# Per-slice readiness waits on the tensor engine for the first product after each pre-normalisation

A Trainium2 kernel in raw Bass, reviewed for correctness before it was run.

## The reference

~~~python
import math
import jax, jax.numpy as jnp
from jax import lax
import numpy as np
D_MODEL = 1024
BATCH = 1
SEQ = 256
DEPTH = 1
DEC_BATCH = 8
DEC_SEQ = 1
PAST_LEN = 2048
PAGE_SIZE = 128
N_HEADS = 16
QK_NOPE = 64
QK_ROPE = 32
QK_DIM = QK_NOPE + QK_ROPE
V_HEAD = 64
Q_LORA = 384
KV_LORA = 256
ROPE_THETA = 10000.0
CONV_CH = 1024
CONV_WIDTH = 31
CONV_BUF = CONV_WIDTH - 1
D_FF = 2816
N_BRANCH = 2
N_MOD = 9
Q_BLOCK = 128
EPS = 1e-6
IN_COLS = Q_LORA + KV_LORA + QK_ROPE + 2 * CONV_CH + N_BRANCH * D_MODEL
kernel_name = 'hybrid_mla_conformer_conv_macaron_step'
def _rmsnorm(x, g):
    xf = x.astype(jnp.float32)
    y = xf * lax.rsqrt(jnp.mean(xf * xf, axis=-1, keepdims=True) + EPS)
    return (y * g.astype(jnp.float32)).astype(x.dtype)
def _layernorm(x, g, b):
    xf = x.astype(jnp.float32)
    mu = jnp.mean(xf, axis=-1, keepdims=True)
    var = jnp.mean(jnp.square(xf - mu), axis=-1, keepdims=True)
    y = (xf - mu) * lax.rsqrt(var + EPS)
    return (y * g.astype(jnp.float32) + b.astype(jnp.float32)).astype(x.dtype)
def _modulate(xn, shift, scale):
    return xn * (1 + scale) + shift
def _swiglu(x, w_in, w_out):
    up, gt = jnp.split(x @ w_in, 2, axis=-1)
    return (jax.nn.silu(gt) * up) @ w_out
def _adaln(c, w_ada, b_ada):
    mod = jax.nn.silu(c) @ w_ada + b_ada
    return jnp.split(mod[:, None, :], N_MOD, axis=-1)
def _rope(x, pos):
    half = x.shape[-1] // 2
    inv = ROPE_THETA ** (-jnp.arange(half, dtype=jnp.float32) / half)
    ang = pos.astype(jnp.float32)[:, None] * inv[None, :]
    cos = jnp.cos(ang)[:, None, :]
    sin = jnp.sin(ang)[:, None, :]
    xf = x.astype(jnp.float32)
    x1, x2 = xf[..., :half], xf[..., half:]
    out = jnp.concatenate([x1 * cos - x2 * sin, x1 * sin + x2 * cos], axis=-1)
    return out.astype(x.dtype)
def _split_in(p):
    cuts = [Q_LORA, Q_LORA + KV_LORA, Q_LORA + KV_LORA + QK_ROPE,
            Q_LORA + KV_LORA + QK_ROPE + 2 * CONV_CH]
    return jnp.split(p, cuts, axis=-1)
def _mla_query(q_a, pos, g_q_lat, w_uq, g_q_head):
    q = jnp.einsum('btr,rhd->bthd', _rmsnorm(q_a, g_q_lat), w_uq)
    q = jnp.concatenate([q[..., :QK_NOPE], _rope(q[..., QK_NOPE:], pos)], axis=-1)
    return _rmsnorm(q, g_q_head)
def _mla_latent(kv_a, k_pe, pos, g_kv_lat):
    return _rmsnorm(kv_a, g_kv_lat), _rope(k_pe[:, :, None, :], pos)[:, :, 0, :]
def _mla_keys(kv_lat, k_rope, w_uk, g_k_head):
    k_nope = jnp.einsum('btl,lhd->bthd', kv_lat, w_uk)
    k_r = jnp.broadcast_to(k_rope[:, :, None, :], k_nope.shape[:-1] + (QK_ROPE,)).astype(k_nope.dtype)
    return _rmsnorm(jnp.concatenate([k_nope, k_r], axis=-1), g_k_head)
def _attn_prompt(q, kv_lat, k_rope, w_uk, w_uv, g_k_head):
    b, t = q.shape[0], q.shape[1]
    k = _mla_keys(kv_lat, k_rope, w_uk, g_k_head)
    v = jnp.einsum('btl,lhd->bthd', kv_lat, w_uv).astype(jnp.float32)
    n_blk = t // Q_BLOCK
    q_blocks = q.reshape(b, n_blk, Q_BLOCK, N_HEADS, QK_DIM).swapaxes(0, 1)
    q_pos = jnp.arange(t, dtype=jnp.int32).reshape(n_blk, Q_BLOCK)
    k_pos = jnp.arange(t, dtype=jnp.int32)
    scale = QK_DIM ** -0.5
    def one_block(args):
        qb, qp = args
        s = jnp.einsum('bqhd,bkhd->bhqk', qb, k).astype(jnp.float32) * scale
        s = jnp.where(k_pos[None, :] <= qp[:, None], s, -jnp.inf)
        p = jax.nn.softmax(s, axis=-1)
        return jnp.einsum('bhqk,bkhd->bqhd', p, v)
    o = lax.map(one_block, (q_blocks, q_pos))
    return o.swapaxes(0, 1).reshape(b, t, N_HEADS, V_HEAD).astype(q.dtype)
def _attn_sample(q, kv_new, kr_new, cache_kv, cache_kr, page_table, w_uk, w_uv, g_k_head):
    b, s = q.shape[0], q.shape[1]
    scale = QK_DIM ** -0.5
    qf = q.astype(jnp.float32)
    def absorb(carry, kv_blk, kr_blk, mask):
        m, l, acc = carry
        k = _mla_keys(kv_blk, kr_blk, w_uk, g_k_head).astype(jnp.float32)
        sc = jnp.einsum('bshd,bphd->bhsp', qf, k) * scale
        if mask is not None:
            sc = jnp.where(mask, sc, -jnp.inf)
        m_new = jnp.maximum(m, jnp.max(sc, axis=-1))
        corr = jnp.exp(m - m_new)
        p = jnp.exp(sc - m_new[..., None])
        l = l * corr + jnp.sum(p, axis=-1)
        acc = acc * corr[..., None] + jnp.einsum('bhsp,bpl->bhsl', p, kv_blk.astype(jnp.float32))
        return (m_new, l, acc)
    def page_step(carry, pages):
        return absorb(carry, cache_kv[pages], cache_kr[pages], None), None
    init = (jnp.full((b, N_HEADS, s), -jnp.inf, jnp.float32),
            jnp.zeros((b, N_HEADS, s), jnp.float32),
            jnp.zeros((b, N_HEADS, s, KV_LORA), jnp.float32))
    carry, _ = lax.scan(page_step, init, page_table.T)
    causal = jnp.arange(s)[None, :] <= jnp.arange(s)[:, None]
    m, l, acc = absorb(carry, kv_new, kr_new, causal[None, None])
    o_lat = acc / l[..., None]
    return jnp.einsum('bhsl,lhd->bshd', o_lat, w_uv.astype(jnp.float32)).astype(q.dtype)
def _conv_branch(glu_in, buf_prev, w_dw, b_dw, g_cn, b_cn, w_conv_out):
    za, zb = jnp.split(glu_in, 2, axis=-1)
    z = za * jax.nn.sigmoid(zb)
    buf = jnp.concatenate([buf_prev.astype(z.dtype), z], axis=1)
    y = lax.conv_general_dilated(buf, w_dw[:, None, :].astype(buf.dtype), window_strides=(1,),
                                 padding='VALID', dimension_numbers=('NWC', 'WIO', 'NWC'),
                                 feature_group_count=CONV_CH) + b_dw
    y = jax.nn.silu(_layernorm(y, g_cn, b_cn))
    return y @ w_conv_out, buf[:, -CONV_BUF:, :]
def _decoder_layer(x, c, pos, attn_fn, conv_buf, wts):
    sf1, cf1, gf1, sm, cm, gm, sf2, cf2, gf2 = _adaln(c, wts['w_ada'], wts['b_ada'])
    h = x + 0.5 * gf1 * _swiglu(_modulate(_rmsnorm(x, wts['g_norm_ffn1']), sf1, cf1),
                                wts['w_ffn1_in'], wts['w_ffn1_out'])
    u = _modulate(_rmsnorm(h, wts['g_norm_mix']), sm, cm)
    q_a, kv_a, k_pe, glu_in, gate_logits = _split_in(u @ wts['w_in'])
    q = _mla_query(q_a, pos, wts['g_q_lat'], wts['w_uq'], wts['g_q_head'])
    kv_lat, k_rope = _mla_latent(kv_a, k_pe, pos, wts['g_kv_lat'])
    o = attn_fn(q, kv_lat, k_rope)
    a_out = jnp.einsum('bthd,hdo->bto', o, wts['w_attn_out'])
    b_out, new_buf = _conv_branch(glu_in, conv_buf, wts['w_dw'], wts['b_dw'],
                                  wts['g_conv_norm'], wts['b_conv_norm'], wts['w_conv_out'])
    g_a, g_b = jnp.split(gate_logits, N_BRANCH, axis=-1)
    merged = jax.nn.sigmoid(g_a) * a_out + jax.nn.sigmoid(g_b) * b_out
    h = h + gm * (merged @ wts['w_out'])
    y = h + 0.5 * gf2 * _swiglu(_modulate(_rmsnorm(h, wts['g_norm_ffn2']), sf2, cf2),
                                wts['w_ffn2_in'], wts['w_ffn2_out'])
    return y, kv_lat, k_rope, new_buf
def setup_inputs(seed: int = 0) -> dict:
    key = jax.random.key(seed)
    ks = jax.random.split(key, 40)
    f32 = jnp.float32
    n_pages = PAST_LEN // PAGE_SIZE
    n_used = DEC_BATCH * n_pages
    n_pool = n_used + max(1, n_used // 4)
    def w(k, shape, fan_in, mult=1.0):
        return jax.random.normal(k, shape, f32) * (mult * fan_in ** -0.5)
    def gain(k, n):
        return 1.0 + 0.1 * jax.random.normal(k, (n,), f32)
    def bias(k, n):
        return 0.02 * jax.random.normal(k, (n,), f32)
    perm = jax.random.permutation(ks[7], n_pool)[:n_used]
    page_table = perm.reshape(DEC_BATCH, n_pages).astype(jnp.int32)
    return {
        'x_prompt': jax.random.normal(ks[0], (BATCH, SEQ, D_MODEL), f32),
        'x_sample': jax.random.normal(ks[1], (DEC_BATCH, DEC_SEQ, D_MODEL), f32),
        'c_prompt': jax.random.normal(ks[2], (BATCH, D_MODEL), f32),
        'c_sample': jax.random.normal(ks[3], (DEC_BATCH, D_MODEL), f32),
        'cache_kv_latent': jax.random.normal(ks[4], (n_pool, PAGE_SIZE, KV_LORA), f32),
        'cache_k_rope': jax.random.normal(ks[5], (n_pool, PAGE_SIZE, QK_ROPE), f32),
        'state_conv': 0.5 * jax.random.normal(ks[6], (DEC_BATCH, CONV_BUF, CONV_CH), f32),
        'page_table': page_table,
        'w_ada': w(ks[8], (D_MODEL, N_MOD * D_MODEL), D_MODEL, 0.5),
        'b_ada': bias(ks[9], N_MOD * D_MODEL),
        'g_norm_ffn1': gain(ks[10], D_MODEL),
        'w_ffn1_in': w(ks[11], (D_MODEL, 2 * D_FF), D_MODEL),
        'w_ffn1_out': w(ks[12], (D_FF, D_MODEL), D_FF),
        'g_norm_mix': gain(ks[13], D_MODEL),
        'w_in': w(ks[14], (D_MODEL, IN_COLS), D_MODEL),
        'g_q_lat': gain(ks[15], Q_LORA),
        'w_uq': w(ks[16], (Q_LORA, N_HEADS, QK_DIM), Q_LORA),
        'g_q_head': gain(ks[17], QK_DIM),
        'g_kv_lat': gain(ks[18], KV_LORA),
        'w_uk': w(ks[19], (KV_LORA, N_HEADS, QK_NOPE), KV_LORA),
        'w_uv': w(ks[20], (KV_LORA, N_HEADS, V_HEAD), KV_LORA),
        'g_k_head': gain(ks[21], QK_DIM),
        'w_attn_out': w(ks[22], (N_HEADS, V_HEAD, D_MODEL), N_HEADS * V_HEAD),
        'w_dw': w(ks[23], (CONV_WIDTH, CONV_CH), CONV_WIDTH),
        'b_dw': bias(ks[24], CONV_CH),
        'g_conv_norm': gain(ks[25], CONV_CH),
        'b_conv_norm': bias(ks[26], CONV_CH),
        'w_conv_out': w(ks[27], (CONV_CH, D_MODEL), CONV_CH),
        'w_out': w(ks[28], (D_MODEL, D_MODEL), D_MODEL),
        'g_norm_ffn2': gain(ks[29], D_MODEL),
        'w_ffn2_in': w(ks[30], (D_MODEL, 2 * D_FF), D_MODEL),
        'w_ffn2_out': w(ks[31], (D_FF, D_MODEL), D_FF),
    }
def reference(x_prompt, x_sample, c_prompt, c_sample, cache_kv_latent, cache_k_rope, state_conv,
              page_table, w_ada, b_ada, g_norm_ffn1, w_ffn1_in, w_ffn1_out, g_norm_mix, w_in,
              g_q_lat, w_uq, g_q_head, g_kv_lat, w_uk, w_uv, g_k_head, w_attn_out, w_dw, b_dw,
              g_conv_norm, b_conv_norm, w_conv_out, w_out, g_norm_ffn2, w_ffn2_in, w_ffn2_out):
    wts = dict(w_ada=w_ada, b_ada=b_ada, g_norm_ffn1=g_norm_ffn1, w_ffn1_in=w_ffn1_in,
               w_ffn1_out=w_ffn1_out, g_norm_mix=g_norm_mix, w_in=w_in, g_q_lat=g_q_lat,
               w_uq=w_uq, g_q_head=g_q_head, g_kv_lat=g_kv_lat, w_attn_out=w_attn_out,
               w_dw=w_dw, b_dw=b_dw, g_conv_norm=g_conv_norm, b_conv_norm=b_conv_norm,
               w_conv_out=w_conv_out, w_out=w_out, g_norm_ffn2=g_norm_ffn2,
               w_ffn2_in=w_ffn2_in, w_ffn2_out=w_ffn2_out)
    pos_prompt = jnp.arange(x_prompt.shape[1], dtype=jnp.int32)
    pos_sample = jnp.arange(x_sample.shape[1], dtype=jnp.int32) + PAST_LEN
    def attn_prompt(q, kv_lat, k_rope):
        return _attn_prompt(q, kv_lat, k_rope, w_uk, w_uv, g_k_head)
    def attn_sample(q, kv_lat, k_rope):
        return _attn_sample(q, kv_lat, k_rope, cache_kv_latent, cache_k_rope, page_table,
                            w_uk, w_uv, g_k_head)
    conv_zero = jnp.zeros((x_prompt.shape[0], CONV_BUF, CONV_CH), x_prompt.dtype)
    y_prompt, y_sample = x_prompt, x_sample
    for _ in range(DEPTH):
        y_prompt, kv_latent_prompt, k_rope_prompt, conv_state_prompt = _decoder_layer(
            y_prompt, c_prompt, pos_prompt, attn_prompt, conv_zero, wts)
        y_sample, kv_latent_sample, k_rope_sample, conv_state_sample = _decoder_layer(
            y_sample, c_sample, pos_sample, attn_sample, state_conv, wts)
    return (y_prompt, y_sample, kv_latent_prompt, k_rope_prompt, conv_state_prompt,
            kv_latent_sample, k_rope_sample, conv_state_sample)
_drawn_inputs = setup_inputs
def setup_inputs(seed=0):
    import zlib
    import numpy as np
    out = dict(_drawn_inputs(seed))
    spreads = {}
    factors = {'cache_kv_latent': 8.0,
     'cache_k_rope': 8.0,
     'g_norm_ffn1': 3.634,
     'g_q_lat': 8.0,
     'g_q_head': 8.0,
     'w_uk': 2.768,
     'g_k_head': 8.0,
     'b_dw': 8.0,
     'g_conv_norm': 4.616,
     'b_conv_norm': 38.804,
     'g_norm_ffn2': 3.858}
    for name, (base, spread) in spreads.items():
        noise = np.random.default_rng([zlib.crc32(name.encode()), seed]).standard_normal(out[name].shape)
        drawn = base * np.exp(spread * noise) if base else spread * noise
        out[name] = __import__('jax').numpy.asarray(drawn.astype(out[name].dtype))
    for name, factor in factors.items():
        out[name] = (out[name] * factor).astype(out[name].dtype)
    return out
~~~

## The kernel before

This version passed the check below.

Parts that the change does not touch are left out, as marked.

~~~python
from contextlib import ExitStack
import numpy as np
import concourse.bass as bass
from concourse import mybir
F32 = mybir.dt.float32
F32R = mybir.dt.float32r
I32 = mybir.dt.int32
ALU = mybir.AluOpType
ACT = mybir.ActivationFunctionType
AX_X = mybir.AxisListType.X
ds = bass.ds
P = 128
D = 1024
KT = D // P
SEQ = 256
NB = 8
T = SEQ + NB
NT = 3
TILES = [(0, 128), (128, 128), (256, NB)]
H = 16
NOPE, ROPE, VH = 64, 32, 64
QK = NOPE + ROPE
QL, KL = 384, 256
LAT = QL + KL + ROPE
LT = (QL + KL) // P
FF = 2816
FT = FF // P
CW = 31
PAST = 2048
PAGE = 128
NPG = PAST // PAGE
PAGES = NB * NPG
NMOD = 9
NS = 1 + NB
EPS = 1e-6
SCALE = QK ** -0.5
NEG = -1e30
SLOT = 1024
Q_ADA, Q_FFN1_IN, Q_FFN1_OUT, Q_QKV, Q_GLU, Q_UQV, Q_GATE, Q_AO, Q_CO, Q_WO, Q_FFN2_IN, Q_FFN2_OUT, Q_END = (
    0, 18, 29, 35, 37, 41, 43, 47, 49, 51, 53, 64, 70)
G_ADA, G_FFN1_IN, G_FFN1_OUT, G_GLU, G_GATE, G_AO, G_CO, G_WO, G_FFN2_IN, G_FFN2_OUT, G_END = (
    0, 36, 47, 51, 55, 63, 67, 71, 75, 86, 90)
SF1, CF1, GF1, SM, CM, GM, SF2, CF2, GF2 = range(NMOD)
V_ADA, V_G1, V_GM, V_G2, V_BDW, V_GCN, V_BCN, V_GQH, V_GKH, V_N = 0, 72, 80, 88, 96, 104, 112, 120, 121, 122
B_GQL, B_GKL, B_GQH, B_GKH, B_N = 0, 384, 640, 736, 832
C_ID, C_MASK, C_ROPE, C_NEW, C_N = 0, 128, 512, 704, 832
OUT_KTS = [(0, 4), (4, 8), (8, 12), (12, 16), (16, 19), (19, 22)]
def constants():
    c = np.zeros((P, C_N), np.float32)
    c[:, C_ID:C_ID + P] = np.eye(P, dtype=np.float32)
    tri = np.where(np.arange(P)[None, :] <= np.arange(P)[:, None], 0.0, NEG)
    c[:, C_MASK:C_MASK + P] = tri
    c[:, C_MASK + 2 * P:C_MASK + 3 * P] = tri
    half = ROPE // 2
    inv = np.float32(10000.0) ** (-np.arange(half, dtype=np.float32) / np.float32(half))
    for t, pos in enumerate([np.arange(128), np.arange(128, 256), np.full(128, PAST)]):
        ang = pos.astype(np.float32)[:, None] * inv.astype(np.float32)[None, :]
        o = C_ROPE + 64 * t
        c[:, o:o + 64] = np.concatenate([np.cos(ang), np.cos(ang), -np.sin(ang), np.sin(ang)], 1)
# ... lines 60 to 63 left out
class Own:
    def __init__(self, eng, sem):
        self.eng, self.sem, self.n, self.i, self.step = eng, sem, 0, None, 0
    def done(self, ins):
        ins.then_inc(self.sem, 1)
        self.n += 1
    def value(self):
        return self.n if self.i is None else self.i * self.step + self.n
    def wait(self):
        self.eng.wait_ge(self.sem, self.value())
    def loop(self, i, step):
        self.i, self.step, self.at = i, step, self.n
    def end(self, trips):
        assert self.n - self.at == self.step, (self.n - self.at, self.step)
        self.n, self.i = self.at + trips * self.step, None
def decoder_layer(nc, x, out):
    ctx = ExitStack()
    with ctx:
        def sem(name):
            return ctx.enter_context(nc.semaphore(name))
        base = [1152]
        def sb(name, shape, dt=F32, at=None):
            size = 4 * int(np.prod(shape[1:]))
            size = (size + 31) // 32 * 32
            if at is None:
                at = base[0]
                base[0] += size
# ... lines 91 to 94 left out
        wL = sb("wL", [P, 4, SLOT], F32R)
        uH = sb("uH", [P, KT, T], F32R)
        uL = sb("uL", [P, KT, T], F32R)
        h = sb("h", [P, KT, T])
        u = sb("u", [P, KT, T])
# ... lines 100 to 111 left out
        W = base[0]
# ... lines 113 to 120 left out
        Z = W + 25088
# ... lines 122 to 125 left out
        X = Z + 17088
# ... lines 127 to 175 left out
        S = sb("S", [P, 2, NPG + 1, H], at=o + 12288)
# ... lines 177 to 209 left out
        KEYS = [[(0, 336, 0, 0), (336, 656, 1, H), (656, 1040, 2, H)],
                [(16, 400, 0, 0), (400, 720, 1, 0), (720, 1056, 2, 0)]]
        SQUARES = [[(0, 2, H, 320, 0), (2, 3, H, 384, 640)], [(0, 1, 0, 384, 0), (1, 3, 0, 320, 384)]]
        SCORES = [(0, 0), (2, 320)]
        PS = ctx.enter_context(nc.psum_tensor("PS", [P, 8, 512], F32))
# ... lines 215 to 227 left out
        g_free = sem("g_free")
        sq_done, ssq_ps, root_done, un_done, uh_done, u_ready = map(
            sem, ["sq_done", "ssq_ps", "root_done", "un_done", "uh_done", "u_ready"])
        sg_done, prod_done, ah_done = sem("sg_done"), sem("prod_done"), sem("ah_done")
        lat_sq, lat_root, lat_ready = sem("lat_sq"), sem("lat_root"), sem("lat_ready")
        use_ps = sem("use_ps")
        use_act, use_dve = sem("use_act"), sem("use_dve")
        FILLED = {n: i + 1 for i, n in enumerate([0, 1, 2, 3, 4, 5, 6, 14, 15, 16, 17, 18])}
        BY_ACT = {n: i + 1 for i, n in enumerate([4, 5, 6, 7, 8, 9, 10, 11, 12, 13, 15, 17, 18])}
        BY_DVE = {n: i + 1 for i, n in enumerate([0, 1, 2, 3])}
# ... lines 238 to 267 left out
        def _(sp):
            def chunk(q, k, src, n_k, width, first=False):
                if not first:
                    sp.wait_ge(w_lo, 4 * q + k - 3)
                sp.dma_start(raw[:, k, 0:n_k * width].rearrange("p (k n) -> p k n", k=n_k), src
# ... lines 273 to 310 left out
            with sp.Fori(1, 18) as j:
                ada_quad(j, False)
            def ffn_in(q0, w):
                v = wview(w)
                with sp.Fori(0, FT // 2) as j:
                    for k in range(4):
                        col = (k // 2) * FF + 256 * j
                        chunk(q0 + j, k, v[:, 4 * (k % 2):4 * (k % 2) + 4, ds(col, 256)], 4, 256)
            def ffn_out(q0, w):
                v = wview(w)
                with sp.Fori(0, 2) as i:
                    for n in range(12):
                        k0, k1 = OUT_KTS[n % 6]
                        col = 512 * i + 256 * (n // 6)
                        chunk(q0 + 3 * i + n // 4, n % 4, v[:, k0:k1, ds(col, 256)], k1 - k0, 256)
            def pair_stage(q0, v, col0, pairs):
                with sp.Fori(0, pairs // 2) as i:
                    for n in range(4):
                        col = col0 + 512 * i + 256 * (n // 2)
                        chunk(q0 + i, n, v[:, 4 * (n % 2):4 * (n % 2) + 4, ds(col, 256)], 4, 256)
            ffn_in(Q_FFN1_IN, x["w_ffn1_in"])
            ffn_out(Q_FFN1_OUT, x["w_ffn1_out"])
            win = wview(x["w_in"])
# ... lines 334 to 368 left out
            def sample_pages(i, s, first):
                b = 2 * i + s
                for g in range(4):
                    if not first:
                        sp.wait_ge(pg_rel, 4 * b + g + 1)
                    for k in range(4):
# ... lines 375 to 391 left out
            pair_stage(Q_WO, wview(x["w_out"]), 0, 4)
            ffn_in(Q_FFN2_IN, x["w_ffn2_in"])
            ffn_out(Q_FFN2_OUT, x["w_ffn2_out"])
            for t, (t0, n) in enumerate(TILES):
# ... lines 396 to 417 left out
        def _(act):
# ... lines 419 to 450 left out
            def prenorm(n):
# ... lines 452 to 455 left out
                act.wait_ge(un_done, 9 * n + 1)
                f(uH[:, :, SEQ:T], u[:, :, SEQ:T], ACT.Copy).then_inc(uh_done, 1)
                shift = (SF1, SM, SF2)[n]
                for kt in range(KT):
                    act.wait_ge(un_done, 9 * n + kt + 2)
                    f(uH[:, kt, 0:SEQ], u[:, kt, 0:SEQ], ACT.Identity,
                      bias=mod[:, KT * shift + kt, 0:1]).then_inc(uh_done, 1)
            def gated_group(q, f0, func, halves):
                def go(j, b):
                    for k in range(4):
                        ahead(q + j, k)
# ... lines 467 to 469 left out
                    if halves:
                        for m in range(2):
                            act.wait_ge(prod_done, f0 + 2 * j + m + 3)
                            f(aH[:, ds(2 * j + m, 1), :].rearrange("p o n -> p (o n)"), a32[:, m, :], ACT.Copy
                              ).then_inc(ah_done, 1)
                return go
            def ffn_in(q0, g0, f0):
                go = gated_group(q0, f0, ACT.Silu, True)
                go(0, 4 * (g0 % 2))
                with act.Fori(0, 5) as i:
                    for n in range(2):
                        go(2 * i + 1 + n, 4 * ((g0 + 1 + n) % 2))
            def ffn_out(q0, last):
                for n in range(24):
                    if not (last and n >= 20):
                        k0, k1 = OUT_KTS[(n + 4) % 6]
                        ahead(q0 + n // 4, n % 4, 256 * (k1 - k0))
            act.wait_ge(x_sb, KT)
            prenorm(0)
            ffn_in(Q_FFN1_IN, G_FFN1_IN, 0)
            ffn_out(Q_FFN1_OUT, False)
            act.wait_ge(g_free, G_GLU + 2)
# ... lines 492 to 503 left out
            f(ss6[:, :], ss6[:, :], ACT.Sqrt, bias=epsc[:, :]).then_inc(lat_root, 1)
            go = gated_group(Q_GLU, 2 * (FT // 2), ACT.Sigmoid, False)
            with act.Fori(0, 2) as i:
                for n in range(2):
                    go(2 * i + n, 4 * ((G_GLU + n) % 2))
            filled(act, 0)
            for j in range(2):
# ... lines 511 to 616 left out
            def sequence(b, s, first=False, last=False):
                for n in range(NPG):
                    pg = NPG * b + n
                    if not (last and n == NPG - 1):
                        page_hi(pg + 1, (n + 1) % NPG)
                    if n == 1 and not first:
                        norm_roots(b - 1, 1 - s)
                    if n == 3 and not first:
                        probabilities(b - 1, 1 - s)
                    page_sq(pg, n, s, b)
# ... lines 627 to 670 left out
            with act.Fori(0, 2) as j:
                for m in range(2):
                    for k in range(2):
                        ahead(Q_CO + j, 2 * m + k)
                    act.wait_ge(mrg_done, 2 * j + m + 1)
                    f(uH[:, ds(4 * j + 2 * m, 2), :], mrg[:, ds(4 * j + 2 * m, 2), :], ACT.Copy).then_inc(mh_done, 1)
            with act.Fori(0, 2) as j:
                for k in range(4):
                    ahead(Q_WO + j, k)
            act.wait_ge(g_free, G_FFN2_IN + 2)
            prenorm(2)
            ffn_in(Q_FFN2_IN, G_FFN2_IN, FT + KT)
            ffn_out(Q_FFN2_OUT, True)
            for t in range(NT):
# ... lines 685 to 689 left out
        def _(dve):
# ... lines 691 to 721 left out
            for kt in range(KT):
                dve.wait_ge(x_ps, kt + 1)
                v.tensor_copy(h[:, kt, :], PS[:, 4 + kt % 4, 0:T]).then_inc(x_sb, 1)
            dve.wait_ge(g_free, G_FFN1_IN + 2)
            for n, (part, g) in enumerate(((CF1, V_G1), (CM, V_GM), (CF2, V_G2))):
                own.done(v.scalar_tensor_tensor(
                    out=amod[:, n, :, :], in0=mod[:, KT * part:KT * part + KT, :], scalar=1.0,
                    in1=vecT[:, g:g + KT].unsqueeze(2).to_broadcast([P, KT, NS]), op0=ALU.add, op1=ALU.mult))
            for part in (GF1, GF2):
                m = mod[:, KT * part:KT * part + KT, :]
                own.done(v.tensor_scalar(m, m, 0.5, None, ALU.mult))
            own.wait()
            def prenorm(n):
# ... lines 735 to 749 left out
                dve.wait_ge(uh_done, 9 * n + 1)
                v.tensor_tensor(uL[:, :, SEQ:T], us, uH[:, :, SEQ:T].bitcast(F32), ALU.subtract).then_inc(u_ready, 1)
                for kt in range(KT):
                    if kt + 1 < KT:
                        scaled(kt + 1)
                    dve.wait_ge(uh_done, 9 * n + kt + 2)
                    v.scalar_tensor_tensor(out=uL[:, kt, 0:SEQ], in0=u[:, kt, 0:SEQ],
                                           scalar=mod[:, shift + kt, 0:1], in1=uH[:, kt, 0:SEQ].bitcast(F32),
                                           op0=ALU.add, op1=ALU.subtract).then_inc(u_ready, 1)
            def ffn_in(q0, g0, f0, h0):
                def go(j, b):
                    for k in range(4):
                        ahead(q0 + j, k)
                    dve.wait_ge(g_free, g0 + j + 2)
                    for m in range(2):
                        dve.wait_ge(sg_done, f0 + 2 * j + m + 1)
# ... lines 766 to 773 left out
                    i_.then_inc(g_free, 1)
                go(0, 4 * (g0 % 2))
                with dve.Fori(0, 5) as i:
                    for n in range(2):
                        go(2 * i + 1 + n, 4 * ((g0 + 1 + n) % 2))
            def residual(m, b, gate, g):
                for n in range(2):
# ... lines 781 to 789 left out
                v.tensor_tensor(hs, hs, tmp8[:, :, :], ALU.add).then_inc(g_free, 1)
            def ffn_out(q0, g0, gate, last):
                for n in range(24):
                    if not (last and n >= 20):
                        k0, k1 = OUT_KTS[(n + 4) % 6]
                        ahead(q0 + n // 4, n % 4, 256 * (k1 - k0))
                    if n % 6 == 5:
                        dve.wait_ge(w_used, 4 * q0 + n + 1)
                        residual(2 * (n // 6), 4 * ((g0 + n // 6) % 2), KT * gate, g0 + n // 6)
            dve.sem_inc(ah_done, 2)
            prenorm(0)
            ffn_in(Q_FFN1_IN, G_FFN1_IN, 0, 0)
            ffn_out(Q_FFN1_OUT, G_FFN1_OUT, GF1, False)
            prenorm(1)
# ... lines 804 to 868 left out
            own.wait()
            own.done(v.tensor_scalar(gqkb[:, :], gqkb[:, :], SCALE, None, ALU.mult))
            v.tensor_scalar(gqk[:, :], gqk[:, :], SCALE, None, ALU.mult).then_inc(rest_sb, 1)
            def head_norm(i, tok3, n, scale_tok=True):
                dve.wait_ge(tok_ss, i + 1)
# ... lines 874 to 953 left out
            for hd in range(H):
# ... lines 955 to 959 left out
                own.wait()
                v.tensor_scalar(pS[:, s, 0:128], pS[:, s, 0:128], rl[:, s, 0:1], None, ALU.mult)
                v.tensor_scalar(pS[:, s, 128:384], pS[:, s, 128:384], rl[:, s, 1:2], None, ALU.mult
                                ).then_inc(pn_done, 1)
                if hd >= 2 and hd % 2 == 0:
                    dve.wait_ge(pv_ps, hd)
                    v.tensor_copy(oT[:, hd // 2 - 1, 0:SEQ], PS[:, 4 + (hd // 2 - 1) % 2, 0:SEQ]).then_inc(o_sb, 1)
            dve.wait_ge(pv_ps, H)
            v.tensor_copy(oT[:, H // 2 - 1, 0:SEQ], PS[:, 4 + (H // 2 - 1) % 2, 0:SEQ]).then_inc(o_sb, 1)
            def page_lo(pg, n, b, s, first):
                dve.wait_ge(kTH_done, pg + 1)
                if n % 4 == 1:
                    own.wait()
                    own.done(v.tensor_copy(Srope[:, s, n - 1:n + 3, :],
                                           PS[:, 0, 384:448].rearrange("p (j h) -> p j h", h=H)))
                if n == 6 and not first:
                    dve.wait_ge(den_ps, b)
                    denominators(b - 1)
# ... lines 978 to 1026 left out
            def latent_out(b):
                dve.wait_ge(pg_rel, 4 * b + 12)
                own.wait()
                v.tensor_scalar(olrow[:, ds(b, 1), :].rearrange("p o n -> p (o n)"), PS[0:H, 1, 0:KL], rden[:, :], None,
                                ALU.mult).then_inc(ol_done, 1)
            def tap(f_, t):
# ... lines 1033 to 1040 left out
            def sequence(b, s, first=False, last=False):
                for n in range(NPG):
                    pg = NPG * b + n
                    if not (last and n == NPG - 1):
                        page_lo(pg + 1, (n + 1) % NPG, b, s, first)
                    tap(b, 2 * n)
                    if n > 0:
                        page_sum(pg - 1, n - 1, s)
                    elif not first:
                        page_sum(pg - 1, NPG - 1, 1 - s)
                    if not first:
                        if n == 0:
                            raw_scores(b - 1, 1 - s)
# ... lines 1054 to 1062 left out
                    if 2 * n + 1 < CW:
                        tap(b, 2 * n + 1)
                    if n == 5 and not last:
                        put_q(b + 1, 1 - s)
                    if n == 13:
# ... lines 1068 to 1119 left out
            own.done(v.reciprocal(rinv[:, :], rs[:, :]))
            own.wait()
            for kt in range(KT):
                v.tensor_tensor(u[:, kt, :], u[:, kt, :], rinv[:, :], ALU.mult).then_inc(yn_done, 1)
            with dve.Fori(2, 4) as j:
                for k in range(4):
                    ahead(Q_GATE + j, k)
            for kt in range(KT):
                dve.wait_ge(yh_done, kt + 1)
                v.tensor_tensor(yL[:, kt, :], u[:, kt, :], yH[:, kt, :].bitcast(F32), ALU.subtract
                                ).then_inc(yl_done, 1)
            dve.wait_ge(g_free, G_AO + 2)
            with dve.Fori(0, 2) as j:
                for m in range(2):
                    for k in range(2):
                        ahead(Q_AO + j, 2 * m + k)
                    dve.wait_ge(w_used, 4 * (Q_AO + j) + 2 * m + 2)
                    b = 4 * ((G_AO + m) % 2)
                    t = ds(4 * j + 2 * m, 2)
                    v.tensor_tensor(mrg[:, t, :], sig[:, t, :], PS[:, b:b + 2, 0:T], ALU.mult).then_inc(g_free, 1)
            with dve.Fori(0, 2) as j:
                own.loop(j, 2)
                for m in range(2):
                    for k in range(2):
                        ahead(Q_CO + j, 2 * m + k)
                    dve.wait_ge(w_used, 4 * (Q_CO + j) + 2 * m + 2)
                    b = 4 * ((G_CO + m) % 2)
                    t = ds(4 * j + 2 * m, 2)
                    own.done(v.tensor_tensor(ctmp[:, :, :], sig[:, ds(KT + 4 * j + 2 * m, 2), :], PS[:, b:b + 2, 0:T],
                                             ALU.mult))
                    own.wait()
                    v.tensor_tensor(mrg[:, t, :], mrg[:, t, :], ctmp[:, :, :], ALU.add).then_inc(mrg_done, 1)
                    dve.wait_ge(mh_done, 2 * j + m + 1)
                    v.tensor_tensor(uL[:, t, :], mrg[:, t, :], uH[:, t, :].bitcast(F32), ALU.subtract
                                    ).then_inc(g_free, 1)
                own.end(2)
            with dve.Fori(0, 2) as j:
                own.loop(j, 2)
                for m in range(2):
                    for k in range(2):
                        ahead(Q_WO + j, 2 * m + k)
                    dve.wait_ge(w_used, 4 * (Q_WO + j) + 2 * m + 2)
                    residual(4 * j + 2 * m, 4 * ((G_WO + m) % 2), KT * GM, G_WO + 2 * j + m)
                own.end(2)
            prenorm(2)
            ffn_in(Q_FFN2_IN, G_FFN2_IN, FT + KT, FT)
            ffn_out(Q_FFN2_OUT, G_FFN2_OUT, GF2, True)
        @block.tensor
        def _(pe):
            mm = nc.tensor.matmul
            tr = nc.tensor.transpose
            def product(dst, a, b, start, stop):
                mm(dst, a[0], b[0], start=start, stop=False)
                mm(dst, a[0], b[1], start=False, stop=False)
                return mm(dst, a[1], b[0], start=False, stop=stop)
            def pair(q, ks, kts, banks, mov, nk):
                for i, (dq, k) in enumerate(ks):
                    pe.wait_ge(w_lo, 4 * (q + dq) + k + 1)
                    k0, k1 = kts[i]
                    for m in range(2):
                        for kt in range(k0, k1):
                            c = slice((kt - k0) * 256 + 128 * m, (kt - k0) * 256 + 128 * m + 128)
                            i_ = product(PS[:, banks + m, 0:mov[0].shape[2]], (wH[:, k, c], wL[:, k, c]),
                                         (mov[0][:, kt, :], mov[1][:, kt, :]), kt == 0, kt == nk - 1)
                    i_.then_inc(w_used, 1)
            pe.wait_ge(memz, 4)
            pe.wait_ge(in_vec, 16 * 13)
            for kt in range(KT):
                tr(PS[:, 0, NS * kt:NS * kt + NS], crow[:, P * kt:P * kt + P], ident[0:NS, 0:NS])
            tr(PS[:, 0, 72:72 + V_N], vrow[0:V_N, :], ident[0:V_N, 0:V_N])
            for kt in range(KT):
                i_ = tr(PS[:, 0, 200 + CW * kt:200 + CW * kt + CW], dwrow[:, P * kt:P * kt + P], ident[0:CW, 0:CW])
            i_.then_inc(vec_ps, 1)
            pe.sem_inc(at_ps, 2)
            pe.wait_ge(vec_sb, 1)
            pe.wait_ge(cs_lo, 1)
            def mod_rows(j, m):
                pe.wait_ge(arow_done, 2 * j + m + 1)
                for i in range(2):
                    k = 2 * m + i
                    pe.wait_ge(w_lo, 4 * (Q_ADA + j) + k + 1)
                    for kt in range(4):
                        c = slice(256 * kt, 256 * kt + 256)
                        i_ = product(PS[0:NS + 1, 4 * m, 0:256], (csH[:, 4 * i + kt, :], csL[:, 4 * i + kt, :]),
                                     (wH[:, k, c], wL[:, k, c]), (i, kt) == (0, 0), (i, kt) == (1, 3))
                    i_.then_inc(w_used, 1)
            def mod_turned(j, m):
                pe.wait_ge(arow_done, 2 * j + m + 3)
                pe.wait_ge(g_free, G_ADA + 2 * j + m + 1)
                for n in range(2):
                    i_ = tr(PS[:, 1 + 4 * m, P * n:P * n + P], arow[:, m, P * n:P * n + P], ident)
                i_.then_inc(at_ps, 1)
            mod_rows(0, 0)
            with pe.Fori(0, 17) as j:
                mod_rows(j, 1)
                mod_turned(j, 0)
                mod_rows(j + 1, 0)
                mod_turned(j, 1)
            mod_rows(17, 1)
            mod_turned(17, 0)
            mod_turned(17, 1)
            pe.wait_ge(g_free, G_FFN1_IN + 2)
            pe.wait_ge(in_gain, 80)
            mm(PS[:, 1, :], ones[0:1, :], grow[0:1, 0:512], start=True, stop=True)
            mm(PS[:, 2, 0:B_N - 512], ones[0:1, :], grow[0:1, 512:B_N], start=True, stop=True).then_inc(gain_ps, 1)
            pe.wait_ge(in_x, 32)
            for kt in range(KT):
                if kt >= 4:
                    pe.wait_ge(x_sb, kt - 3)
                c = slice(P * kt, P * kt + P)
                for t in range(2):
                    tr(PS[:, 4 + kt % 4, 128 * t:128 * t + 128], xrow[:, t, c], ident)
                tr(PS[:, 4 + kt % 4, SEQ:T], xsrow[:, c], ident[0:NB, 0:NB]).then_inc(x_ps, 1)
            pe.wait_ge(in_st, 32)
            pe.wait_ge(x_sb, KT)
            for i in range(2):
                for kt in range(KT):
                    i_ = tr(PS[:, 4 + 2 * i + kt // 4, 120 * (kt % 4):120 * (kt % 4) + 120],
                            strow[:, i, P * kt:P * kt + P], ident[0:120, 0:120])
            i_.then_inc(st_ps, 1)
            pe.wait_ge(gain_sb, 1)
            def prenorm(n):
                for kt in range(KT):
                    pe.wait_ge(sq_done, KT * n + kt + 1)
                    i_ = mm(PS[:, 2, 0:T], ones[:, :], u[:, kt, :], start=(kt == 0), stop=(kt == KT - 1))
                i_.then_inc(ssq_ps, 1)
            def ffn_in(q0, g0):
                ks = [(0, k) for k in range(2)], [(0, k) for k in range(2, 4)]
                kts = [(0, 4), (4, 8)]
                def go(j, b):
                    pe.wait_ge(g_free, g0 + j + 1)
                    pair(q0 + j, ks[0], kts, b, (uH, uL), KT)
                    pair(q0 + j, ks[1], kts, b + 2, (uH, uL), KT)
                go(0, 4 * (g0 % 2))
                with pe.Fori(0, 5) as i:
                    for n in range(2):
                        go(2 * i + 1 + n, 4 * ((g0 + 1 + n) % 2))
            def ffn_out(q0, g0):
                pe.wait_ge(g_free, g0 + 2)
                with pe.Fori(0, 2) as i:
                    for n in range(2):
                        pe.wait_ge(g_free, g0 + 2 * i + n + 1)
                        ks = [((6 * n + c) // 4, (6 * n + c) % 4) for c in range(6)]
                        pair(q0 + 3 * i, ks, OUT_KTS, 4 * ((g0 + n) % 2), (aH, aL), FT)
            def pairs(q0, g0, mov, lo_, hi_):
                with pe.Fori(lo_, hi_) as j:
                    for m in range(2):
                        pe.wait_ge(g_free, g0 + 2 * j + m + 1)
                        pair(q0 + j, [(0, 2 * m), (0, 2 * m + 1)], [(0, 4), (4, 8)], 4 * ((g0 + m) % 2), mov, KT)
            prenorm(0)
            pe.wait_ge(st_sb, 4)
            pe.wait_ge(u_ready, KT + 1)
            ffn_in(Q_FFN1_IN, G_FFN1_IN)
            ffn_out(Q_FFN1_OUT, G_FFN1_OUT)
            prenorm(1)
            pe.wait_ge(u_ready, 2 * (KT + 1))
            for kt in range(KT):
                q, k = Q_QKV + kt // 4, kt % 4
                pe.wait_ge(w_lo, 4 * q + k + 1)
                for t, (t0, n) in enumerate(TILES):
                    a = (uH[:, kt, t0:t0 + n], uL[:, kt, t0:t0 + n])
                    product(PS[0:n, 2 * t, 0:QL], a, (wH[:, k, 0:QL], wL[:, k, 0:QL]), kt == 0, kt == KT - 1)
                    i_ = product(PS[0:n, 2 * t + 1, 0:LAT - QL], a, (wH[:, k, QL:LAT], wL[:, k, QL:LAT]),
                                 kt == 0, kt == KT - 1)
                i_.then_inc(w_used, 1)
            def glu(j, b):
                pe.wait_ge(g_free, G_GLU + j + 1)
                pair(Q_GLU + j, [(0, 0), (0, 1)], [(0, 4), (4, 8)], b, (uH, uL), KT)
                pair(Q_GLU + j, [(0, 2), (0, 3)], [(0, 4), (4, 8)], b + 2, (uH, uL), KT)
            pe.wait_ge(lat_ready, NT)
            with pe.Fori(0, 2) as i:
                for n in range(2):
                    glu(2 * i + n, 4 * ((G_GLU + n) % 2))
            pe.wait_ge(g_free, G_GATE + 2)
            for j in range(2):
                for t, (t0, n) in enumerate(TILES):
                    tr(PS[:, j, t0:t0 + n], lat[0:n, t, QL + 128 * j:QL + 128 * j + 128], ident[0:n, 0:n])
            for kt in range(KT):
                i_ = tr(PS[0:CW - 1 + NB, 2 + kt // 4, 128 * (kt % 4):128 * (kt % 4) + 128],
                        zbuf[:, kt, SEQ:CW - 1 + T], ident)
            i_.then_inc(use_ps, 1)
            for j in range(3):
                for t, (t0, n) in enumerate(TILES):
                    tr(PS[:, 4 + j, t0:t0 + n], lat[0:n, t, 128 * j:128 * j + 128], ident[0:n, 0:n])
            tr(PS[0:ROPE, 7, 0:NB], krope[0:NB, 2, :], ident[0:NB, 0:NB]).then_inc(use_ps, 1)
            for t, (t0, n) in enumerate(TILES):
                if t == 0:
                    pe.wait_ge(wukl_done, 1)
                    pe.wait_ge(latL_done, 2)
                    read(pe, 0)
                if t == 2:
                    read(pe, 1)
                for c in range(2):
                    for kt in range(2):
                        i_ = product(PS[0:n, 2 * t + c, :],
                                     (latH[:, 3 + kt, t0:t0 + n], latL[:, 3 + kt, t0:t0 + n]),
                                     (wukH[:, kt, 512 * c:512 * c + 512], wukL[:, kt, 512 * c:512 * c + 512]),
                                     kt == 0, kt == 1)
                if t >= 1:
                    i_.then_inc(use_ps, 1)
            read(pe, 2)
            for j in range(H // 2):
                for kt in range(2):
                    at = KL * j + 128 * kt
                    i_ = tr(PS[:, at // 512, at % 512:at % 512 + 128], wukF[:, kt, 128 * j:128 * j + 128], ident)
            i_.then_inc(use_ps, 1)
            def by_head(use, tok):
                b = 4 * (use % 2)
                for hd in range(H):
                    i_ = tr(PS[0:QK, b + hd // 4, 128 * (hd % 4):128 * (hd % 4) + 128], tok[:, hd, :], ident)
                i_.then_inc(use_ps, 1)
            for t in range(2):
                read(pe, 3 + t)
                pe.wait_ge(tok_done, t + 1)
                by_head(5 + t, ktok[t])
# ... lines 1335 to 1400 left out
            def values(hd):
# ... lines 1402 to 1404 left out
                pe.wait_ge(pT_sb, hd + 1)
                if hd % 2 == 0 and hd >= 4:
                    pe.wait_ge(o_sb, hd // 2 - 1)
                mm(PS[a, b, 0:SEQ], vtok[:, 0, vc], pTs[:, hd % 2, 0:SEQ], start=True, stop=False)
# ... lines 1409 to 1424 left out
            def turn(use, s, n, pg, b, first):
# ... lines 1426 to 1430 left out
                if n % 4 == 1:
                    mm(PS[:, 0, 384:448], krT[:, (n // 4) % 2, :],
                       qbd[:, ds(b, 1), :, :].rearrange("p o j h -> p (o j h)"), start=True, stop=True)
                if n == 6 and not first:
                    denominator(b - 1, 1 - s)
                tr(PS[:, 0, 0:128], kv2[:, NPG * s + n, 0:128], ident)
# ... lines 1437 to 1456 left out
                if n % 4 == 3:
                    i_.then_inc(pg_rel, 1)
            def sequence(b, s, use, first=False, last=False):
                for n in range(NPG):
                    pg = NPG * b + n
                    if n + 1 < NPG:
                        turn(use, s, n + 1, pg + 1, b, first)
                    elif not last:
                        turn(use + s, 1 - s, 0, pg + 1, b + 1, False)
                    keys(b, s, n, pg)
                    if not first and 4 <= n < 12:
                        for m in range(2):
                            page_values(b - 1, 1 - s, 2 * (n - 4) + m)
            pe.wait_ge(o_sb, H // 2)
            turn(0, 0, 0, 0, 0, True)
            sequence(0, 0, 0, first=True)
            with pe.Fori(0, 3) as i:
                sequence(2 * i + 1, 1, i)
                sequence(2 * i + 2, 0, i + 1)
            sequence(7, 1, 3, last=True)
            denominator(7, 1)
            for n in range(NPG):
                page_values(7, 1, n)
            pe.wait_ge(ol_done, NB + 1)
            for kt in range(2):
                for b in range(NB):
                    i_ = tr(PS[:, 0, 128 * kt + H * b:128 * kt + H * b + H], olrow[:, b, 128 * kt:128 * kt + 128],
                            ident[0:H, 0:H])
            i_.then_inc(use_ps, 1)
            pe.wait_ge(os_sb, 1)
            pe.wait_ge(in_wuv, 16)
            for hd in range(H):
                a = slice(64 * (hd % 2), 64 * (hd % 2) + 64)
                for kt in range(2):
                    i_ = mm(PS[a, 1, NB * (hd // 2):NB * (hd // 2) + NB], wuvF[:, kt, VH * hd:VH * hd + VH],
                            olat[:, kt, hd, :], start=(kt == 0), stop=(kt == 1))
            i_.then_inc(os_ps, 1)
            pe.wait_ge(os_sb, 2)
            pe.wait_ge(y_done, 1)
            for kt in range(KT):
                i_ = mm(PS[:, 2, 0:T], ones[:, :], u[:, kt, :], start=(kt == 0), stop=(kt == KT - 1))
            i_.then_inc(mean_ps, 1)
            pairs(Q_GATE, G_GATE, (uH, uL), 0, 2)
            for kt in range(KT):
                pe.wait_ge(ysq_done, kt + 1)
                i_ = mm(PS[:, 3, 0:T], ones[:, :], mrg[:, kt, :], start=(kt == 0), stop=(kt == KT - 1))
            i_.then_inc(var_ps, 1)
            pairs(Q_GATE, G_GATE, (uH, uL), 2, 4)
            pe.wait_ge(ol2_done, KT)
            pairs(Q_AO, G_AO, (oH, oL), 0, 2)
            pe.wait_ge(yl_done, KT)
            pairs(Q_CO, G_CO, (yH, yL), 0, 2)
            pe.wait_ge(g_free, G_WO + 2)
            pairs(Q_WO, G_WO, (uH, uL), 0, 2)
            prenorm(2)
            pe.wait_ge(u_ready, 3 * (KT + 1))
            ffn_in(Q_FFN2_IN, G_FFN2_IN)
            ffn_out(Q_FFN2_OUT, G_FFN2_OUT)
            pe.wait_ge(g_free, G_END + 2)
            for t, (t0, n) in enumerate(TILES):
                for kt in range(KT):
                    i_ = tr(PS[0:n, 2 * t + kt // 4, 128 * (kt % 4):128 * (kt % 4) + 128], h[:, kt, t0:t0 + n], ident)
                i_.then_inc(fin_ps, 1)
INPUTS = ["x_prompt", "x_sample", "c_prompt", "c_sample", "cache_kv_latent", "cache_k_rope", "state_conv",
          "page_table", "w_ada", "b_ada", "g_norm_ffn1", "w_ffn1_in", "w_ffn1_out", "g_norm_mix", "w_in",
          "g_q_lat", "w_uq", "g_q_head", "g_kv_lat", "w_uk", "w_uv", "g_k_head", "w_attn_out", "w_dw", "b_dw",
          "g_conv_norm", "b_conv_norm", "w_conv_out", "w_out", "g_norm_ffn2", "w_ffn2_in", "w_ffn2_out"]
OUTPUTS = [("y_prompt", (1, SEQ, D)), ("y_sample", (NB, 1, D)), ("kv_latent_prompt", (1, SEQ, KL)),
           ("k_rope_prompt", (1, SEQ, ROPE)), ("conv_state_prompt", (1, CW - 1, D)),
           ("kv_latent_sample", (NB, 1, KL)), ("k_rope_sample", (NB, 1, ROPE)),
           ("conv_state_sample", (NB, CW - 1, D))]
def kernel(**inputs):
    import concourse.bacc as bacc
    from concourse.bass_utils import run_bass_kernel_spmd
    nc = bacc.Bacc("TRN2", target_bir_lowering=False, num_devices=1, dynamic_dma_scratch_size=1024)
    arrays = {name: np.ascontiguousarray(inputs[name]) for name in INPUTS}
    arrays["const"] = constants()
    x = {name: nc.dram_tensor(f"in_{name}", a.shape, mybir.dt.from_np(a.dtype), kind="ExternalInput").ap()
         for name, a in arrays.items()}
    out = {name: nc.dram_tensor(f"out_{name}", shape, F32, kind="ExternalOutput").ap() for name, shape in OUTPUTS}
    decoder_layer(nc, x, out)
    r = run_bass_kernel_spmd(nc, [{f"in_{name}": a for name, a in arrays.items()}], core_ids=[0])
    return tuple(r.results[0][f"out_{name}"] for name, _ in OUTPUTS)
~~~

## The change

After each of the three pre-normalisations, the tensor engine used to wait until all eight 128-row slices of the normalised activation had been split into `uH` and `uL`. The change lets the first product of FFN1, the QKV projection and the first product of FFN2 start on slice `kt` as soon as that slice and the sample columns are ready. `pair` gains an optional `norm` argument that puts a `u_ready` wait in front of each `kt` on the first pass, and the QKV loop gets the same wait inline. Matrix work then overlaps the tail of the splitting on ScalarE and VectorE.

~~~diff
--- before.py
+++ after.py
@@ -1171,14 +1171,16 @@
             def product(dst, a, b, start, stop):
                 mm(dst, a[0], b[0], start=start, stop=False)
                 mm(dst, a[0], b[1], start=False, stop=False)
                 return mm(dst, a[1], b[0], start=False, stop=stop)
-            def pair(q, ks, kts, banks, mov, nk):
+            def pair(q, ks, kts, banks, mov, nk, norm=None):
                 for i, (dq, k) in enumerate(ks):
                     pe.wait_ge(w_lo, 4 * (q + dq) + k + 1)
                     k0, k1 = kts[i]
                     for m in range(2):
                         for kt in range(k0, k1):
+                            if norm is not None and m == 0:
+                                pe.wait_ge(u_ready, (KT + 1) * norm + kt + 2)
                             c = slice((kt - k0) * 256 + 128 * m, (kt - k0) * 256 + 128 * m + 128)
                             i_ = product(PS[:, banks + m, 0:mov[0].shape[2]], (wH[:, k, c], wL[:, k, c]),
                                          (mov[0][:, kt, :], mov[1][:, kt, :]), kt == 0, kt == nk - 1)
                     i_.then_inc(w_used, 1)
@@ -1242,16 +1244,16 @@
                 for kt in range(KT):
                     pe.wait_ge(sq_done, KT * n + kt + 1)
                     i_ = mm(PS[:, 2, 0:T], ones[:, :], u[:, kt, :], start=(kt == 0), stop=(kt == KT - 1))
                 i_.then_inc(ssq_ps, 1)
-            def ffn_in(q0, g0):
+            def ffn_in(q0, g0, norm):
                 ks = [(0, k) for k in range(2)], [(0, k) for k in range(2, 4)]
                 kts = [(0, 4), (4, 8)]
-                def go(j, b):
+                def go(j, b, norm=None):
                     pe.wait_ge(g_free, g0 + j + 1)
-                    pair(q0 + j, ks[0], kts, b, (uH, uL), KT)
+                    pair(q0 + j, ks[0], kts, b, (uH, uL), KT, norm)
                     pair(q0 + j, ks[1], kts, b + 2, (uH, uL), KT)
-                go(0, 4 * (g0 % 2))
+                go(0, 4 * (g0 % 2), norm)
                 with pe.Fori(0, 5) as i:
                     for n in range(2):
                         go(2 * i + 1 + n, 4 * ((g0 + 1 + n) % 2))
             def ffn_out(q0, g0):
@@ -1267,16 +1269,15 @@
                         pe.wait_ge(g_free, g0 + 2 * j + m + 1)
                         pair(q0 + j, [(0, 2 * m), (0, 2 * m + 1)], [(0, 4), (4, 8)], 4 * ((g0 + m) % 2), mov, KT)
             prenorm(0)
             pe.wait_ge(st_sb, 4)
-            pe.wait_ge(u_ready, KT + 1)
-            ffn_in(Q_FFN1_IN, G_FFN1_IN)
+            ffn_in(Q_FFN1_IN, G_FFN1_IN, 0)
             ffn_out(Q_FFN1_OUT, G_FFN1_OUT)
             prenorm(1)
-            pe.wait_ge(u_ready, 2 * (KT + 1))
             for kt in range(KT):
                 q, k = Q_QKV + kt // 4, kt % 4
                 pe.wait_ge(w_lo, 4 * q + k + 1)
+                pe.wait_ge(u_ready, KT + 1 + kt + 2)
                 for t, (t0, n) in enumerate(TILES):
                     a = (uH[:, kt, t0:t0 + n], uL[:, kt, t0:t0 + n])
                     product(PS[0:n, 2 * t, 0:QL], a, (wH[:, k, 0:QL], wL[:, k, 0:QL]), kt == 0, kt == KT - 1)
                     i_ = product(PS[0:n, 2 * t + 1, 0:LAT - QL], a, (wH[:, k, QL:LAT], wL[:, k, QL:LAT]),
@@ -1508,10 +1509,9 @@
             pairs(Q_CO, G_CO, (yH, yL), 0, 2)
             pe.wait_ge(g_free, G_WO + 2)
             pairs(Q_WO, G_WO, (uH, uL), 0, 2)
             prenorm(2)
-            pe.wait_ge(u_ready, 3 * (KT + 1))
-            ffn_in(Q_FFN2_IN, G_FFN2_IN)
+            ffn_in(Q_FFN2_IN, G_FFN2_IN, 2)
             ffn_out(Q_FFN2_OUT, G_FFN2_OUT)
             pe.wait_ge(g_free, G_END + 2)
             for t, (t0, n) in enumerate(TILES):
                 for kt in range(KT):
~~~

## The check

The check is the build for the chip, then a run in the instruction-level simulator with its race detector on. The run must end, and the outputs must be finite and agree with the reference within bounds. The ways it can end:

A. it passes
B. a data race: two accesses to the same memory (SBUF, PSUM or DRAM) that nothing orders, a PSUM bank conflict among them
C. a semaphore race: a wait that different increments can meet, or an increment or clear that is not ordered with a wait and can change what the wait sees
D. deadlock or hang: instructions wait on each other for ever, whether the build finds the cycle, the simulator stops, or the run times out
E. NaN or inf turns up in an output or on the way
F. wrong values: finite, but they differ from the reference by more than the check allows
G. a read of memory that was never written or still holds another tile's data, or an access out of bounds
H. the build refuses the kernel: no space, an operand or instruction that the hardware rules do not allow, or a check of the builder such as low-precision accumulation
I. the chip stops the program with an error

## The review, before the run

**Counts on `u_ready`.** VectorE's `prenorm(n)` increments once for `uL[:, :, SEQ:T]`, then once per `kt` for `uL[:, kt, 0:SEQ]`. That makes 9 per call, matching the old totals `KT + 1`, `2 * (KT + 1)` and `3 * (KT + 1)`.
- Slice `kt` is finished at `9n + kt + 2`.
- `pair` waits for `(KT + 1) * norm + kt + 2`: 2..9 for norm 0 and 20..27 for norm 2.
- QKV waits for `KT + 1 + kt + 2`, which is 11..18.
- All three match, and the last wait of each stage equals the old full wait.

**Data behind the count.** The product reads all 264 columns of `uH[:, kt, :]` and `uL[:, kt, :]`.
- The sample columns of every slice are covered by the first increment, and each wait value is at least two.
- `uH` comes from ScalarE. VectorE passes `dve.wait_ge(uh_done, 9 * n + kt + 2)` before the increment, so the wait orders PE behind ScalarE as well.
- Slices still being written are separate 1056-byte rows, so later writes do not touch the row being read.

**Passes without a wait.** In `pair` only `m == 0` waits.
- `m == 1` runs after `m == 0` over the same `k0..k1`, so its slices are already ready.
- The second `pair` of `go` (`ks[1]`) follows the wait for `kt = 7`.
- Inside `Fori`, `go` is called without `norm`. Its own default `norm=None` shadows the outer argument, so no loop trip carries the wait.
- `norm=0` is handled by `is not None`.

**PSUM.** This is the most exposed area, because PE now writes banks while `prenorm` is still running on the other engines.
- FFN1's first group has `g0 = 36`, so it uses banks 0–3. Bank 2 holds the sum of squares.
- QKV uses banks 0–5, again including bank 2. FFN2 has `g0 = 75`, hence banks 4–7.
- Bank 2 feeds the root that every scaled slice needs, so its read must precede any `u_ready` increment of that norm. Even the smallest wait is behind it.
- The remaining overlapped work is `scaled(kt + 1)`, the ScalarE `Identity` into `uH` and the VectorE `scalar_tensor_tensor` into `uL`. The visible operands are all in SBUF. The body of `scaled` is omitted, but the visible convolution norm uses `rinv` and `rs` as SBUF tiles.
- The residual reads of banks 4–5 and 0–1 come before the squares, because the norm needs the finished `h`. PE's `sq_done` waits therefore cover them.
- The gain copies and the state copies keep `gain_sb` and `st_sb`.

**Weight slots.** `w_used` for the first chunk can now arrive while VectorE is still on `uL` slices 4–7. It permits reuse of that weight slot only. The matmuls that read the slot precede the increment in PE order, and nothing in the slot overlaps `uL`. ScalarE and VectorE reach their `ahead` calls after their own `prenorm`.

**Deadlock.** Each matmul now needs a subset of what it needed before. PE makes no new increment, and no engine waits on PE between `ssq_ps` and the end of `prenorm`. In QKV, the second quad's `w_lo` needs VectorE past `prenorm(1)`, as before.

**Semaphore determinism.** `u_ready` has one producer, VectorE, and is never cleared in the shown code. Waiting at intermediate values of a single-engine counter is the existing pattern of `un_done` and `uh_done`, in the same helper that passed.

**Accumulation and numerics.** Order, `start` and `stop` flags, operands and widths are unchanged. A wait between matmuls of an open group already occurred through `w_lo`. The PSUM page of the Trainium skill ties accumulation to the flags and the written bits, and neither changes here.

**Least trusted place:** the omitted start of VectorE's `prenorm`. A PSUM read inside `scaled` would now overlap PE writes. The `rs`/`rinv` usage elsewhere makes that unlikely.

Chances: A 94%, B 3%, C 1%, D 0.5%, E 0.3%, F 0.5%, G 0.3%, H 0.3%, I 0.1%.

Forecast: A.

## The result

The version passed the check.

## Which parts matter

Each of these was run through the same check:

- the change without its part at lines 1181 to 1181 (from `c = slice((kt - k0) * 256 + 128 * m, (kt - k0) * 256 + 128 * m + 128)`) of the kernel before: read memory that it had not written, or went out of bounds ("RuntimeError: Attempt to read data for sbuf tensor uH_52 (id: 9) accessed memory that's uninitialized")
- the change without its part at lines 1279 to 1279 (from `for t, (t0, n) in enumerate(TILES):`) of the kernel before: failed with a data race ("PsumBankConflict: PSUM bank conflict (core 0): Activation READ(PS) and the earlier PE WRITE(PS) both use PSUM bank 2, partitions 0-31, and nothing orders them: the earlier instruction is PE instruction #2604 and engine Activation is only synchronized with PE instructions through #2595. Two engines may not access one 2048-byte PSUM bank within the same 32-partition quadrant at the same time, reads included and whether or not their bytes overlap (here partitions 0-127 on PE and 0-127 on Activation): the bank is one single-ported RAM per partition and the h")

## Why

The check passed. The two runs with a part left out show that the new waits do two jobs. They hold the matmuls until the operands are written, and they keep the tensor engine out of PSUM bank 2 until the sum of squares has been read.

**Operand readiness in `pair`.** VectorE's `prenorm(n)` increments `u_ready` once for the sample columns and once per slice, nine times per call.
- Slice `kt` is therefore finished at `9n + kt + 2`, which is the value in `pe.wait_ge(u_ready, (KT + 1) * norm + kt + 2)`: 2 to 9 for norm 0 and 20 to 27 for norm 2.
- VectorE passes `dve.wait_ge(uh_done, 9 * n + kt + 2)` before each slice increment. One count thus covers ScalarE's `uH` slice and VectorE's `uL` slice.
- The matmul reads all 264 columns. Its sample columns are behind the first increment, and the smallest wait is two.

The run without this wait failed with "RuntimeError: Attempt to read data for sbuf tensor uH_52 (id: 9) accessed memory that's uninitialized". The full wait before `ffn_in` was already gone, so no other wait shown tied those matmuls to `uH`. A never-written `uH` fits norm 0, its first use; the message does not name the stage.

**Passes without a wait.** Only `m == 0` waits, because `m == 1` repeats the same `k0..k1` later in PE order. The second `pair` in `go` follows the wait for slice 7. The loop trips call `go` with its own default `norm=None`, and by then the first call has waited for every slice.

**PSUM bank 2 in QKV.** `prenorm` on PE sums squares into `PS[:, 2, 0:T]`. QKV tile 1 writes `PS[0:n, 2 * t, 0:QL]`, which is bank 2 again. With six matmuls for tile 0, the seventh matmul of `kt = 0` is the first to write it.

The run without `pe.wait_ge(u_ready, KT + 1 + kt + 2)` failed with a `PsumBankConflict` on bank 2. Activation's read met PE instruction #2604 while Activation was only synchronised through #2595. By this point `uH` holds data from norm 0, which fits a failure other than an uninitialised read.

With the wait, the first value, 11, lies behind `uh_done` at 11, which ScalarE reaches with its first two `uH` writes of that norm. That ScalarE's read of bank 2 comes first is an inference, since the head of its `prenorm` is not printed. The passing run agrees with it.

**The FFN products and bank 2.** FFN1's first group uses banks 0 to 3, but bank 2 belongs to the second `pair`, after the wait for slice 7. FFN2 starts with `g0 = 75`, so its first group uses banks 4 to 7.

**Small slips, not run.** Waiting for `kt + 1` in place of `kt + 2` would let PE read slice `kt` while its prompt columns were still being written. It would still sit behind the root, so bank 2 would probably stay safe.

**Not settled.** FFN2 has no run of its own, because the part in `pair` serves both norms and the run stopped at its first failure. The QKV waits for `kt` 4 to 7 may be redundant, if the weight splits for the second quad follow `prenorm(1)` on VectorE, but `ahead` is not printed. No run shows time saved.

## On a chip

No chip run is shown, so the time gained by the overlap is open. The PSUM page of the Trainium skill says the hardware neither arbitrates nor stalls when two engines meet in one bank and quadrant: it raises an error and data can be wrong, so the ordering through `u_ready` has to hold on the chip as well. That ordering rests on the code, where each `u_ready` increment is attached to the VectorE instruction that writes `uL`, which comes after a wait on `uh_done`.

## The review in hindsight

The forecast was right. Two steps decided it: the exact count of `u_ready` at `9n + kt + 2`, and the bank 2 argument, "its read must precede any `u_ready` increment of that norm. Even the smallest wait is behind it." The two runs with a part left out failed at these two places, one on an unwritten `uH` and one on bank 2.

The review put PSUM first among the exposed areas and listed QKV's banks as 0–5, "again including bank 2". That is where the second run broke. It did not name ScalarE as the reader of bank 2; that the QKV wait separates that read from PE's write follows from its argument. Its least trusted place, a possible PSUM read inside `scaled`, did not turn into a fault.

## What to carry to other kernels

When one full wait is split into per-slice waits, count the increments per call and check that each slice's value covers every producer and every column the consumer reads. Then ask what else the old wait ordered: here the same wait also kept new matmuls out of a PSUM bank that another engine had still to read. For each stage, list the banks it writes before the last slice's wait and compare them with the bank the preceding reduction used and any other bank that another engine may still access.
